# A change to a kernel

A Trainium2 kernel in raw Bass. Each change is traced through the code before it is run; then its result is given, and at the end why.

## The inputs

From the reference program:

~~~python
D_MODEL = 1024
BATCH = 1
SEQ = 256
DEPTH = 2
HEAD_DIM = 64
ROPE_THETA = 500000.0
ROPE_FRAC = 4
EPS = 1e-6
Q_BLOCK = 128
A_WIDTH = D_MODEL // 2
A_GROUPS = 4
A_GDIM = A_WIDTH // A_GROUPS
A_CHUNK = 128
B_HEADS = 8
B_QK_DIM = 32
B_V_DIM = 2 * B_QK_DIM
B_WIDTH = B_HEADS * B_V_DIM
C_WIDTH = D_MODEL // 2
C_KERNEL = 31
D_HEADS = 8
D_KV_GROUPS = 2
D_WIDTH = D_HEADS * HEAD_DIM
CMP_BLOCK = 32
CMP_STRIDE = 16
CMP_HIDDEN = 2 * HEAD_DIM
SLC_BLOCK = 64
SLC_TOPK = 16
WINDOW = 512
MEM_TOKENS = 256
M_HEADS = 4
M_WIDTH = M_HEADS * HEAD_DIM
MIX_WIDTH = A_WIDTH + B_WIDTH + M_WIDTH
EVEN_SPLITS = (A_WIDTH, A_WIDTH, A_WIDTH,
               2 * B_HEADS * B_QK_DIM, 2 * B_HEADS * B_QK_DIM, B_WIDTH, B_WIDTH,
               M_WIDTH, M_WIDTH)
ODD_SPLITS = (C_WIDTH, C_WIDTH, C_WIDTH,
              D_WIDTH, 6 * D_KV_GROUPS * HEAD_DIM, 3 * D_HEADS, D_WIDTH,
              M_WIDTH, M_WIDTH)
EVEN_IN = sum(EVEN_SPLITS)
ODD_IN = sum(ODD_SPLITS)
D_RNN = D_MODEL
def setup_inputs(seed=0):
    out = dict(first_inputs(seed))
    for name, value in second_inputs(seed + 1).items():
        if name != "x":
            out[name + "_2"] = value
    return out
def setup_inputs(seed=0):
    import zlib
    import numpy as np
    out = dict(_drawn_inputs(seed))
    spreads = {}
    factors = {'mem_norm': 7.841,
     'l0_a_vnorm': 4.243,
     'l0_b_qnorm': 2.963,
     'l0_b_knorm': 2.703,
     'l0_b_lk1': 2.986,
     'l0_b_lq2': 8.0,
     'l0_b_subln': 3.196,
     'l0_m_qnorm': 8.0,
     'l0_m_knorm': 8.0,
     'l1_c_conv_b': 3.689,
     'l1_c_norm': 3.106,
     'l1_d_qnorm': 7.143,
     'l1_d_knorm': 7.319,
     'l1_d_cmp_pos_k': 8.0,
     'l1_d_cmp_pos_v': 8.0,
     'l1_m_qnorm': 8.0,
     'l1_m_knorm': 8.0,
     'norm_mix_g_2': 2.896,
     'norm_ffn_g_2': 3.319,
     'lru_ba_2': 8.0,
     'lru_bx_2': 5.959,
     'kv_ada_b_2': 6.417,
     'kv_norm_g_2': 8.0,
     'mla_kv_latent_g_2': 8.0,
     'mla_q_latent_g_2': 8.0,
     'final_g_2': 2.812}
    for name, (base, spread) in spreads.items():
        noise = np.random.default_rng([zlib.crc32(name.encode()), seed]).standard_normal(out[name].shape)
        drawn = base * np.exp(spread * noise) if base else spread * noise
        out[name] = __import__('jax').numpy.asarray(drawn.astype(out[name].dtype))
    for name, factor in factors.items():
        out[name] = (out[name] * factor).astype(out[name].dtype)
    return out
~~~

## The kernel

This version passes the check below. Parts that the changes do not touch are left out, as marked.

~~~python
import math
from contextlib import ExitStack
import numpy as np
import concourse.bass as bass
from concourse import mybir
F32 = mybir.dt.float32
F32R = mybir.dt.float32r
I32 = mybir.dt.int32
U32 = mybir.dt.uint32
ALU = mybir.AluOpType
ACT = mybir.ActivationFunctionType
AX = mybir.AxisListType
P = 128
S = 256
NT = S // P
D = 1024
KD = D // P
# ... lines 18 to 66 left out
    def __call__(self, ins, sem=None, wait=True):
        sem = self.own if sem is None else sem
# ... lines 69 to 74 left out
def build(nc, I, out, upto=99):
    ctx = ExitStack()
    counts = {}
    lasting = lambda name: ctx.enter_context(nc.semaphore(name))
    of_stage, cleared = [], []
    def sem(name):
        of_stage.append(nc.alloc_semaphore(name))
        return of_stage[-1]
# ... lines 83 to 98 left out
    def place(name, shape, dt=F32, size=None):
        n = size or int(np.prod(shape[1:])) * 4
        t = nc.alloc_sbuf_tensor_at(name, list(shape), dt, offset=at[0])
# ... lines 102 to 109 left out
    iota = place("iota_row", [P, P])
    stats = place("stats", [P, 64])
    CS = place("silu_c", [P, KD])
    X = place("x_res", [P, NT, D])
# ... lines 114 to 117 left out
    GROW = place("gate_row", [P, D])
    TMP = place("gated", [P, 512])
    RINGS = at[0] = AUX + 4 * KD * S * 2
    HT = place("h_t", [P, KD, S])
    slot_e1 = place("slot_e1", [P, S])
    slot_e2 = place("slot_e2", [P, S])
    slot_g = place("slot_gate", [P, S])
# ... lines 125 to 135 left out
    assert WORK_END <= TOP, (WORK_END, TOP)
    slots = [nc.alloc_sbuf_tensor_at(f"panel{i}", [P, SLOT // 4], F32, offset=o)
             for i, o in enumerate((PANELS, PANELS + SLOT, WORK_END - SLOT))]
    MOD_RING = WORK_END - SLOT - 16384
    mod_ring = nc.alloc_sbuf_tensor_at("mod_ring", [P, 3, D], F32, offset=MOD_RING)
    CROW = nc.alloc_sbuf_tensor_at("silu_c_row", [P, D], F32, offset=MOD_RING + 12288)
    class Zone:
        def __init__(self):
            self.at, self.n, self.limit = WORK, 0, MOD_RING
        def __call__(self, name, shape, dt=F32):
            self.n += 1
            t = nc.alloc_sbuf_tensor_at(f"{name}_{self.n}", list(shape), dt, offset=self.at)
            self.at += (int(np.prod(shape[1:])) * 4 + 31) // 32 * 32
            assert self.at <= self.limit, (name, self.at, self.limit)
# ... lines 150 to 152 left out
    banks = [bank_pair[:, i, :] for i in range(2)] + [nc.alloc_psum_tensor(f"bank{i}", [P, 512], F32) for i in range(2, 8)]
# ... lines 154 to 173 left out
    pn["even_out"] = wide(I["l0_w_out"], KMIX, D)
# ... lines 175 to 183 left out
    pn["odd_out"] = wide(I["l1_w_out"], KMIX, D)
    lru_panels = lambda n0, groups: panel([rows_by_k(I["lru_w_in_2"][0], KD, n0, 512)], groups)
    pn["lru_rec"] = [lru_panels(D + 512 * i, 2) for i in range(2)]
# ... lines 187 to 191 left out
    pn["lru_out"] = wide(I["lru_w_out_2"][0], KD, D)
    pn["peer_q0"] = wide(I["peer_w_q_2"][0], KD, 2 * D)
# ... lines 194 to 201 left out
    pn["ukv"] = [panel([stacked(I["mla_w_uk_2"], 2, 0, D), stacked(I["mla_w_uv_2"], 2, 2, D)], 8)]
    pn["uq"] = [panel([rows_by_k(I["mla_w_uq_2"][0], 3, 0, MLA_HEADS * QK)], 6)]
    pn["mla_out"] = wide(I["mla_w_o_2"][0], KD, D)
    pn["peer_q1"] = wide(I["peer_w_q_2"][1], KD, 2 * D)
# ... lines 206 to 233 left out
    load_early = []
    def issue_early(sp):
        load_small(sp, load_early)
        load_early.clear()
    def bcast(vec):
        return vec.partition_broadcast(P)
    def keep_streaming(bank, n):
        for _ in range(n):
            nc.tensor.matmul(bank[:, 0:NVT * P], ident[:, :], COLS[:, :], start=True, stop=True, skip_group_check=True)
    class Stage:
        count = 0
    def stage():
        Stage.count += 1
        return Stage.count <= upto
    mod_tiles = [w[n0:n0 + P, :] for w, total in ((I["ada_w_2"][0], 6 * D), (I["ada_w_2"][1], 6 * D), (I["kv_ada_w_2"], 2 * D))
                 for n0 in range(0, total, P)]
# ... lines 250 to 256 stand in the diff
        def load(self, sp, steps):
            while self.loads < min((self.steps_planned + steps) // 2 + 3, self.total // 2):
                q = self.loads
                if q >= 3:
                    sp.wait_ge(mod_used, q - 2)
                sp.dma_start(mod_ring[:, q % 3, :], mod_tiles[q]).then_inc(mod_loaded[q % 3], 16)
                self.loads += 1
            self.steps_planned += steps
        def add(self, f, dve, steps):
            for _ in range(min(steps, self.total - self.steps)):
                q = self.steps // 2
                if self.steps % 2:
                    dve.wait_ge(mod_loaded[q % 3], 16 * (q // 3) + 16)
                    w = mod_ring[:, q % 3, :]
                    f(nc.vector.scalar_tensor_tensor(w, w, 1.0, CROW[:, :], ALU.mult, ALU.mult,
                                                     accum_out=MOD[:, q:q + 1]), mod_used)
                self.steps += 1
    modulation = Modulation()
    def project(name, lhs, evac, owner, K=KD, width=None, chunks=None, ahead=3, mod_steps=0,
# ... lines 276 to 287 left out
        plan = mod_steps if type(mod_steps) is list else [mod_steps] * len(todo)
        before = lambda j: m0 + sum(plan[:max(j, 0)])
# ... lines 290 to 622 left out
    def inverse_root(f, v, y, t, mean_done, root_done, eng, done=None):
# ... lines 624 to 628 left out
    def normed(xn, width=D):
# ... lines 630 to 681 left out
    def rows_at(offset):
        return nc.alloc_sbuf_tensor_at(f"normed_rows{Stage.count}", [P, NT, D], F32, offset=offset)
# ... lines 684 to 696 left out
    def transpose_all(pieces, loads=()):
# ... lines 698 to 703 left out
        with StageBlock() as block:
# ... lines 705 to 717 left out
            def body(eng, who, get):
                f = get.on(eng)
                for i, (dst, src) in enumerate(pieces):
# ... lines 721 to 724 left out
                    parts = dst if type(dst) is list else [(dst, 0, c)]
# ... lines 726 to 737 left out
    def group_norms(f, eng, ss, todo, mean_done, root_done, sq):
# ... lines 739 to 743 left out
        done = []
        for i in range(len(todo) + 2):
            if i < len(todo):
                src, _, _, d = todo[i]
                G = src.shape[1]
                assert G * d <= D // 2
                o = (i % 2) * (D // 2)
# ... lines 751 to 791 left out
    def ropes(f, eng, todo, half, tmp):
        before = None
        room = tmp.shape[1] // 2
        used = [0, 0]
        for i in range(len(todo) + 1):
            now = None
            if i < len(todo):
                x, cos, sin = todo[i]
                p, G, _ = x.shape
                assert 4 * G * half <= room
# ... lines 802 to 817 left out
    def attention(steps, score_banks=(0, 1, 6, 7), beside=None):
# ... lines 819 to 837 left out
        slot = lambda s, x: HT[:, (2 * s + x) % 8, :]
        with StageBlock() as block:
# ... lines 840 to 901 left out
            def _(dve):
# ... lines 903 to 905 left out
                def score(s, x):
# ... lines 907 to 912 left out
                    mask = w["mask"][x] if type(w["mask"]) is list else w["mask"]
# ... lines 914 to 1004 left out
    def pool_constants(f, pool, ident_ready):
# ... lines 1006 to 1014 left out
        f(nc.gpsimd.iota(iota[:, :], pattern=[[1, P]], base=0, channel_multiplier=0,
# ... lines 1016 to 1023 left out
    sq = nc.alloc_sbuf_tensor_at("squares_rows", [P, D], F32, offset=WORK + 18048)
    def first_block():
        if not stage():
            return
        memx = zone("mem_rows", [P, NT, D])
        xn = zone("normed", [P, NT, D])
# ... lines 1030 to 1048 left out
        with StageBlock() as block:
# ... lines 1050 to 1106 left out
            def _(act):
# ... lines 1108 to 1125 left out
                def copy(who, k):
# ... lines 1127 to 1130 left out
                    f(nc.scalar.activation(HT[:, k, :], banks[4 + k % 4][:, 0:S], ACT.Copy, scale=gain[:, k:k + 1]),
# ... lines 1132 to 1144 left out
                for q in range(2 * KD):
# ... lines 1146 to 1148 left out
                    if i == 0:
                        act.wait_ge(of_mem["copied_act" if k % 2 else "copied_dve"], k // 2 + 1)
                        nc.scalar.activation(HTH[:, k, :], HT[:, k, :], ACT.Copy).then_inc(src_high, 1)
# ... lines 1152 to 1168 left out
            def _(dve):
                f = dve_f.on(dve)
                v = nc.vector
                def mean(who):
# ... lines 1173 to 1179 left out
                    f(v.tensor_scalar(stats[:, c:c + NT], stats[:, c:c + NT], 1.0 / D, EPS, ALU.mult, ALU.add), done["mean"])
# ... lines 1181 to 1187 left out
                def copy(who, k):
# ... lines 1189 to 1193 left out
                    f(v.tensor_scalar(HT[:, k, :], banks[4 + k % 4][:, 0:S], gain[:, k:k + 1], None, ALU.mult),
# ... lines 1195 to 1205 left out
                for q in range(2 * KD):
# ... lines 1207 to 1209 left out
                    if i == 0:
                        dve.wait_ge(src_high, k + 1)
                        nc.vector.tensor_tensor(HTL[:, k, :], HT[:, k, :], HTH[:, k, :].bitcast(F32), ALU.subtract)\
# ... lines 1213 to 1272 left out
        def evac(f, who, i, t, bank, free, x_done=None):
# ... lines 1274 to 1307 left out
    def even_input():
# ... lines 1309 to 1326 left out
        room = HT[:, :, :].rearrange("p k s -> p (k s)")
# ... lines 1328 to 1453 left out
        with StageBlock() as block:
# ... lines 1455 to 1462 left out
            def _(dve):
# ... lines 1464 to 1467 left out
                for q, (i, k) in enumerate(slices):
                    if i == 0:
                        dve.wait_ge(src_high, k + 1)
                        nc.vector.tensor_tensor(HTL[:, k, :], HT[:, k, :], HTH[:, k, :].bitcast(F32), ALU.subtract)\
# ... lines 1472 to 1482 left out
                    while debt > 0:
# ... lines 1484 to 1494 left out
                        if type(got) is str:
# ... lines 1496 to 1499 left out
                for got in work:
                    if type(got) is str and got not in at:
# ... lines 1502 to 1506 left out
            def _(pe):
# ... lines 1508 to 1542 left out
                for q, (i, k) in enumerate(slices):
# ... lines 1544 to 1548 left out
                    if q == 0:
                        wait_panel(pe, ps[0])
                        for t in range(NT):
                            last = nc.tensor.matmul(acc_bank(g0 + t)[:, :], HT[:, 0, t * P:(t + 1) * P], slots[ps[0] % 3][:, 0:512],
# ... lines 1553 to 1571 left out
            def _(act):
# ... lines 1573 to 1623 left out
                for q, (i, k) in enumerate(slices):
# ... lines 1625 to 1639 left out
                    if i == 0:
                        nc.scalar.activation(HTH[:, k, :], HT[:, k, :], ACT.Copy).then_inc(src_high, 1)
# ... lines 1642 to 1743 left out
    def conv_tile(name, shape):
        nonlocal conv_room
        t = nc.alloc_sbuf_tensor_at(name, shape, F32, offset=conv_room)
        conv_room += int(np.prod(shape[1:])) * 4
        assert conv_room <= RINGS
# ... lines 1749 to 1775 left out
    def odd_input():
# ... lines 1777 to 1793 left out
        turned_act, turned_dve, _, turn_ahead, turn_behind = turned_rows(odd_rows, [(HT, C("l1_norm", 0, 8), None)])
# ... lines 1795 to 1798 left out
        with StageBlock() as block:
# ... lines 1800 to 1807 left out
            def _(pe):
# ... lines 1809 to 1879 left out
                for i, p in enumerate(ps):
# ... lines 1881 to 1883 left out
                    for t in range(NT):
                        j = 2 * i + t
                        wait_acc_free(pe, group(j))
                        for k in range(KD):
                            if j == 0:
                                turn_ahead(pe, k)
                            last = nc.tensor.matmul(acc_bank(group(j))[:, 0:n], HT[:, k, t * P:(t + 1) * P], w[:, k, :],
# ... lines 1891 to 2290 left out
    def lru_block():
# ... lines 2292 to 2300 left out
        assert gout == g0 + len(order)
# ... lines 2302 to 2310 left out
        turned_act, turned_dve, _, turn_ahead, turn_behind = turned_rows(lru_rows, [(HT, GM[:, 0, :], sh1)])
        with StageBlock() as block:
# ... lines 2313 to 2329 left out
            def _(pe):
                def wide_group(g, w, cols):
                    wait_acc_free(pe, g)
                    for h in range(2):
                        for k in range(KD):
                            if g == g0 and h == 0:
                                turn_ahead(pe, k)
                            last = nc.tensor.matmul(acc_bank(g)[:, h * S:(h + 1) * S],
                                                    w[:, k, cols + h * P:cols + h * P + P], HT[:, k, :],
# ... lines 2339 to 2532 left out
    def peer(l, q_name, rows_in, jobs_in, gate_cols, normed_at=None, gains=None):
# ... lines 2534 to 2540 left out
        IDX = zone("key_index", [P, H, 2, NT, TOPK], U32)
        IDF = zone("key_index_f", [P, H, 2, NT, TOPK])
        FULL = 4
        NC = FULL * TOPK + (TOPK - FULL) * (TOPK // FULL)
        CDF = zone("cand_decode_f", [P, 2, 2, NT * TOPK])
        CAND = zone("candidates", [P, 2, NT, NC])
        CV = zone("cand_values", [P, H, NT, TOPK])
        CI = zone("cand_index", [P, H, NT, TOPK], U32)
        CII = CI[:, :, :, :].bitcast(I32)
        CD = zone("cand_decode", [P, H, 4, NT * TOPK], I32)
        C12F = zone("cand_pair_f", [P, H, 2, NT * TOPK])
        EQ = zone("pick", [P, H, 2 * NT * TOPK, TOPK])
        EN = zone("expert_keys", [P, 3, NT, SLOTS])
        SUM = zone("gate_sums", [P, NT * H])
        UE = zone("early_u", [P, 3, D])
        UT_AT = RINGS + 36864
        ACTED = nc.alloc_sbuf_tensor_at(f"early_acted{l}", [P, EARLY, S], F32, offset=UT_AT)
        head = ROUTED - 1
        def head_products(lo, hi):
            for k in range(lo, hi):
                last = nc.tensor.matmul(banks[7][:, 0:S], UE[:, head % 3, k * P:(k + 1) * P], HT[:, k, :],
                                        start=(k == 0), stop=(k == KD - 1))
            return last
        v_loaded = [lasting(f"peer{l}_v_loaded{i}") for i in range(2)]
        v_high, v_low = lasting(f"peer{l}_v_high"), lasting(f"peer{l}_v_low")
        if stage():
            ps = pn[q_name]
            g0 = first_group[ps[0]]
            owners.extend("a" for _ in range(H))
            keys_loaded = small[0] + 16
            scored, sc_ready, keys_done, decode_in, decoded, exp_in, exp_out, high = (
                sem(f"peer{l}_{x}") for x in ("scored", "scores_copied", "keys_done", "pairs",
                                              "decoded", "shifted", "exped", "h_high"))
            early_loaded = [sem(f"peer{l}_early_u_loaded{i}") for i in range(3)]
            keys_copied = sem(f"peer{l}_keys_copied")
            turned_act, turned_dve, turned_there, turn_ahead, turn_behind = turned_rows(rows_in, jobs_in)
            early_acted, early_copied = sem(f"peer{l}_early_acted"), sem(f"peer{l}_early_copied")
            ranked, ranks_turned = sem(f"peer{l}_ranked"), sem(f"peer{l}_ranks_turned")
            HEAD_FIRST = 4
            with StageBlock() as block:
                @block.sync
                def _(sp):
# ... lines 2583 to 2585 left out
                    for n in range(ROUTED):
                        if n >= 3:
                            sp.wait_ge(early_acted, n - 2)
                        sp.dma_start(UE[:, n % 3, :], I["peer_u_2"][l][n * P:(n + 1) * P, :]).then_inc(early_loaded[n % 3], 16)
                @block.tensor
                def _(pe):
# ... lines 2592 to 2604 left out
                    for h in range(H):
# ... lines 2606 to 2608 left out
                        for half in range(2):
                            for k in range(KD):
                                if h == 0 and half == 0:
                                    turn_ahead(pe, k)
                                last = nc.tensor.matmul(acc_bank(g0 + h)[:, half * S:(half + 1) * S],
                                                        panel_block(slots[p % 3], h, half, k), HT[:, k, :],
# ... lines 2615 to 2621 left out
                    for n in range(ROUTED):
                        pe.wait_ge(early_loaded[n % 3], 16 * (n // 3) + 16)
                        if n == ROUTED - 1:
# ... lines 2625 to 2627 left out
                        for k in range(KD):
                            last = nc.tensor.matmul(banks[6 + n % 2][:, 0:S], UE[:, n % 3, k * P:(k + 1) * P], HT[:, k, :],
# ... lines 2630 to 2636 left out
                    pe.wait_ge(early_copied, ROUTED - 2)
                    head_products(0, HEAD_FIRST)
                @block.scalar
                def _(act):
                    f = act_f.on(act)
                    def copy_early(n):
                        act.wait_ge(early_acted, n + 1)
                        nc.scalar.activation(ACTED[:, n, :], banks[6 + n % 2][:, 0:S], ACT.Copy).then_inc(early_copied, 1)
# ... lines 2645 to 2651 left out
                    nc.scalar.activation(HTH[:, :, :], HT[:, :, :], ACT.Copy).then_inc(high, 1)
# ... lines 2653 to 2666 left out
                    for n in range(ROUTED - 2):
# ... lines 2668 to 2675 left out
                    copy_early(ROUTED - 2)
                    for i, slot in enumerate((slot_e1, slot_e2)):
# ... lines 2678 to 2689 left out
                def _(dve):
# ... lines 2691 to 2695 left out
                    f(v.tensor_tensor(HTL[:, :, :], HT[:, :, :], HTH[:, :, :].bitcast(F32), ALU.subtract), wait=False)
# ... lines 2697 to 2703 left out
                    for h in range(H + 2):
# ... lines 2705 to 2778 left out
                        if pairs:
                            dve.wait_ge(dve_order, done["pairs"])
                            n = 2 * NT * TOPK
                            v.tensor_tensor(EQ[:, e, :, :], C12F[:, e, :, :].rearrange("p i s -> p (i s)").unsqueeze(2)
                                            .broadcast_to([P, n, TOPK]),
                                            iota[:, 0:TOPK].unsqueeze(1).broadcast_to([P, n, TOPK]),
# ... lines 2785 to 2813 left out
                        sum_up(h)
                    gw = EN[:, 2, :, :].rearrange("p t (h k) -> p (t h) k", h=H)
                    dve.wait_ge(exp_out, 1)
                    f(v.tensor_reduce(SUM[:, :], gw, AX.X, ALU.add))
                    f(v.reciprocal(SUM[:, :], SUM[:, :]))
                    f(v.tensor_tensor(gw, gw, SUM[:, :].unsqueeze(2).broadcast_to([P, th, TOPK]), ALU.mult))
        NB = N_KEYS
        o = RINGS
        def ring(name, shape, dt=F32):
            nonlocal o
            t = nc.alloc_sbuf_tensor_at(f"{name}{l}", [P] + shape, dt, offset=o)
            o += int(np.prod(shape)) * 4
            assert o <= WORK
            return t
        VR, UR, AA = ring("v_ring", [2, D]), ring("u_ring", [2, D]), ring("activated", [2, S])
        WH, WL = ring("weighted_high", [S], F32R), ring("weighted_low", [S], F32R)
        VP = ring("v_parts", [2, 2, D], F32R)
# ... lines 2831 to 2840 stand in the diff
        CRAW = nc.alloc_sbuf_tensor_at(f"c_row{l}", [P, D], F32, offset=WORK + 3 * 4 * D)
# ... lines 2842 to 2848 stand in the diff
            plain, gated = sem(f"peer{l}_plain_onehots"), sem(f"peer{l}_gated")
            pool_hot, rows_copied = sem(f"peer{l}_pool_onehots"), sem(f"peer{l}_rows_copied")
            table_u = [sem(f"peer{l}_table_u_loaded{i}") for i in range(2)]
            table_acted, table_copied = sem(f"peer{l}_table_acted"), sem(f"peer{l}_table_copied")
            head_acted, head_copied = sem(f"peer{l}_head_acted"), sem(f"peer{l}_head_copied")
            gates_turned, gates_copied = sem(f"peer{l}_gates_turned"), sem(f"peer{l}_gates_copied")
            ACT_TOKENS = 2
# ... lines 2856 to 2862 stand in the diff
                if type(value) is not int or value > 0:
                    eng.wait_ge(s, value)
            def token(n, u):
                return slice(4 * n + u, 4 * n + u + 1) if type(n) is int else bass.ds(4 * n + u, 1)
            row = banks[4][:, 0:P]
            with StageBlock() as block:
                @block.sync
                def _(sp):
                    for n in range(EARLY - ROUTED):
                        if n >= 2:
                            sp.wait_ge(table_acted, n - 1)
                        sp.dma_start(UG[:, n % 2, :], I["peer_u_2"][l][(ROUTED + n) * P:(ROUTED + n + 1) * P, :])\
                            .then_inc(table_u[n % 2], 16)
                    sp.wait_ge(table_acted, EARLY - ROUTED)
                    for b in range(2):
                        sp.dma_start(VR[:, b, :], I["peer_v_2"][l][b * P:(b + 1) * P, :]).then_inc(v_loaded[b], 16)
                @block.vector
                def _(dve):
                    def step(n, s):
                        at_least(dve, built, n - R4 + 1)
                        rows = row.unsqueeze(1)
                        tok = slice(4 * n, 4 * n + ACT_TOKENS) if type(n) is int else bass.ds(4 * n, ACT_TOKENS)
                        nc.vector.tensor_tensor(O1[:, s, 0:ACT_TOKENS, :], rows.broadcast_to([P, ACT_TOKENS, P]),
                                                slot_e1[:, tok].unsqueeze(2).broadcast_to([P, ACT_TOKENS, P]),
                                                ALU.is_equal).then_inc(plain, 1)
                        tok = slice(4 * n, 4 * n + 4) if type(n) is int else bass.ds(4 * n, 4)
                        last = nc.vector.tensor_tensor(O2[:, s, :, :], rows.broadcast_to([P, 4, P]),
                                                       slot_e2[:, tok].unsqueeze(2).broadcast_to([P, 4, P]), ALU.is_equal)
                        if type(n) is int and n == 0:
                            dve.wait_ge(gates_copied, 1)
                        for u in range(ACT_TOKENS, ACT_TOKENS if s == POOL_TWO else POOL_TOKEN):
                            last = nc.vector.tensor_scalar(O1[:, s, u, :], row, slot_e1[:, token(n, u)],
                                                           slot_g[:, token(n, u)], ALU.is_equal, ALU.mult)
                        last.then_inc(hot, 1)
                    nc.vector.tensor_copy(row, iota[:, :]).then_inc(rows_copied, 1)
                    dve.wait_ge(rows_copied, 1)
                    for s in range(R4):
                        step(s, s)
                    with dve.Fori(1, S // 16) as i:
                        for s in range(R4):
                            step(R4 * i + s, s)
                    dve.wait_ge(v_high, 1)
                    nc.vector.tensor_tensor(VL[0], VR[:, 0, :], VH[0].bitcast(F32), ALU.subtract).then_inc(v_low, 1)
                @block.gpsimd
                def _(pool):
                    pool.wait_ge(gates_copied, 1)
# ... lines 2909 to 2915 stand in the diff
                            nc.gpsimd.tensor_scalar(O1[:, n % R4, ACT_TOKENS, :], iota[:, :], slot_e1[:, tok], slot_g[:, tok],
                                                    ALU.is_equal, ALU.mult).then_inc(pool_hot, 1)
                @block.tensor
                def _(pe):
                    def step(n, s):
                        pe.wait_ge(hot, n + 1)
                        pe.wait_ge(pool_hot, n + 1 + (n + R4 - POOL_TWO) // R4)
# ... lines 2923 to 2930 stand in the diff
                        last = nc.tensor.transpose(banks[5][:, t * P:(t + 1) * P], EN[:, 2, t, :], ident[:, :])
                    last.then_inc(gates_turned, 1)
                    head_products(HEAD_FIRST, KD).then_inc(head_acted, 1)
                    for n in range(S // 4):
                        step(n, n % R4)
                        if n < last_step and early_in(n + 1) > early_in(n):
                            b, k = divmod(early_in(n), KD)
                            if k == 0:
                                pe.wait_ge(table_u[b % 2], 16 * (b // 2) + 16)
                                if b >= 2:
                                    pe.wait_ge(table_copied, b - 1)
                                elif b:
                                    pe.wait_ge(head_copied, 1)
                            last = nc.tensor.matmul(banks[6 + b % 2][:, 0:S], UG[:, b % 2, k * P:(k + 1) * P], HT[:, k, :],
                                                    start=(k == 0), stop=(k == KD - 1))
                            if k == KD - 1:
                                last.then_inc(table_acted, 1)
                @block.scalar
                def _(act):
                    def gate(n, s):
                        act.wait_ge(plain, n + 1)
                        for u in range(ACT_TOKENS):
                            last = nc.scalar.activation(O1[:, s, u, :], O1[:, s, u, :], ACT.Copy, scale=slot_g[:, token(n, u)])
                        last.then_inc(gated, 1)
                    def store(n, s):
                        act.wait_ge(built, n + 1)
                        tok = slice(4 * n, 4 * n + 4) if type(n) is int else bass.ds(4 * n, 4)
                        nc.scalar.activation(G[:, :, tok], banks[s][:, :].rearrange("p (t e) -> p e t", t=4), ACT.Copy)\
                            .then_inc(stored, 1)
                    def copy_table(n):
                        act.wait_ge(table_acted, n + 1)
                        nc.scalar.activation(ACTED[:, ROUTED + n, :], banks[6 + n % 2][:, 0:S], ACT.Copy).then_inc(table_copied, 1)
                    act.wait_ge(gates_turned, 1)
                    nc.scalar.activation(slot_g[:, :], banks[5][:, 0:S], ACT.Copy).then_inc(gates_copied, 1)
                    act.wait_ge(gates_copied, 1)
                    gate(0, 0)
                    nc.scalar.activation(stats[:, 56 + l:57 + l], ident[:, 0:1], ACT.Gelu)
                    for n in range(1, S // 4):
                        gate(n, n % R4)
                        if n == 1:
                            act.wait_ge(head_acted, 1)
                            nc.scalar.activation(ACTED[:, head, :], banks[7][:, 0:S], ACT.Copy).then_inc(head_copied, 1)
                        store(n - 1, (n - 1) % R4)
                        if n - 2 in early_end:
                            copy_table(early_end.index(n - 2))
                        if n == S // 4 - R4:
                            act.wait_ge(v_loaded[0], 16)
                            nc.scalar.activation(VH[0], VR[:, 0, :], ACT.Copy).then_inc(v_high, 1)
                    store(S // 4 - 1, R4 - 1)
# ... lines 2980 to 2985 stand in the diff
            u_dram, v_dram = I["peer_u_2"][l], I["peer_v_2"][l]
            if l == 0:
                tile_loaded = [sem(f"late_tile_loaded{i}") for i in range(4)]
                tile_used, row_ready = sem("late_tile_used"), sem("late_row_ready")
                TILES = nc.alloc_sbuf_tensor_at("late_tiles", [P, 4, D], F32, offset=WORK)
                crow_loaded = small[0] + 16
                late = [[] for _ in range(NB)]
                for n in range(len(mod_tiles) - EARLY_TILES):
                    late[22 + 3 * n // 2].append(n)
                ROW_AT = 18
            def tiles_at(b):
                return late[b]
            end_at = [WORK + 32768]
            def end_tile(name, shape, dt=F32):
                t = nc.alloc_sbuf_tensor_at(f"{name}{l}", [P] + shape, dt, offset=end_at[0])
                end_at[0] += (int(np.prod(shape)) * 4 + 31) // 32 * 32
                return t
            DIAG, ONES, ROW = end_tile("gate_diag", [KD, P]), end_tile("gate_ones", [P]), end_tile("gate_columns", [D])
            GS, XN, FG = end_tile("gated_sum", [NT, 2, 512]), end_tile("final_rows", [NT, D]), end_tile("final_gain", [D])
            diag_ready, columns_ready, row_stored, gated_done, first_applied, x_dve, x_pool, squared = (
                sem(f"peer{l}_{x}") for x in ("diag_ready", "columns_ready", "row_stored", "sum_gated", "first_applied", "x_dve",
                                              "x_pool", "squared"))
            if l == 0:
                XN = rows_at(normed_at)
                end_act, end_dve = normed(XN)
            out_ready, out_done, mean_done, root_done = (
                sem(f"peer{l}_{x}") for x in ("out_ready", "out_stored", "end_mean", "end_root"))
            fg_there = small[0] + (32 if l == 0 else 16)
# ... lines 3014 to 3039 stand in the diff
                    if l == 0:
                        for b in range(EARLY + 2, NB):
                            if b == ROW_AT:
                                sp.wait_ge(w_full, 16)
                                load_small(sp, [(CRAW[:, :], bcast(I["c_2"][0]))])
                            step(b, b % 2)
                            for n in tiles_at(b):
                                if n == 3:
                                    sp.wait_ge(row_ready, 2)
                                if n < 4:
                                    sp.wait_ge(w_full, 4 * n + 4)
                                else:
                                    sp.wait_ge(tile_used, n - 3)
                                sp.dma_start(TILES[:, n % 4, :], mod_tiles[EARLY_TILES + n]).then_inc(tile_loaded[n % 4], 16)
                        sp.wait_ge(applied, NB)
                        load_panels(sp, pn["dkv"][0] + 2)
                    else:
                        with sp.Fori(EARLY // 2 + 1, NB // 2) as i:
# ... lines 3058 to 3066 left out
                def _(pe):
                    def act_on(b, k):
                        at_least(pe, summed, b - EARLY - 1)
                        pe.wait_ge(ut_low, b - EARLY + 1)
# ... lines 3071 to 3077 left out
                    def apply(b, k, final, opens=False):
                        pe.wait_ge(v_low, b + 1)
# ... lines 3080 to 3089 left out
                        last.then_inc(applied, 1)
                    def step(b, k, acts=True, final=False):
                        if acts:
                            act_on(b + 1, 1 - k)
                        apply(b, k, final, opens=type(b) is int and b == 0)
                    keep_streaming(banks[2], 2)
                    for b in range(EARLY):
                        step(b, b % 2, acts=b + 1 >= EARLY)
                    with pe.Fori(EARLY // 2, NB // 2 - 1) as i:
# ... lines 3099 to 3109 left out
                def pipeline(eng, split_u, split_v, other, first=lambda b, s: None, after=None, lead=EARLY, near_end=None):
                    other(0, 0)
                    def step(b, k, lap, more=True, others=True):
                        late_block = type(b) is not int or b + 1 >= EARLY
                        if more and (late_block or b + 2 >= EARLY):
                            split_u(b + 2, k, lap + 1)
                        if others:
                            if late_block:
                                first(b + 1, 1 - k)
                                split_v(b + 1, 1 - k, lap + k)
                                other(b + 1, 1 - k)
                            else:
                                other(b + 1, 1 - k)
                                split_v(b + 1, 1 - k, lap + k)
                    for b in range(lead):
                        step(b, b % 2, b // 2)
                    if after is None:
                        with eng.Fori(lead // 2, NB // 2 - 1) as i:
                            for k in range(2):
                                step(2 * i + k, k, i)
                    else:
                        for b in range(EARLY, NB - 2):
                            step(b, b % 2, b // 2)
                            after(b)
                    if near_end:
                        near_end()
                    for k in range(2):
                        step(NB - 2 + k, k, NB // 2 - 1, more=False, others=k < 1)
                @block.scalar
                def _(act):
                    def split_u(b, s, lap):
                        act.wait_ge(u_loaded[s], 16 * (lap - EARLY // 2) + 16)
# ... lines 3142 to 3152 stand in the diff
                        if type(b) is int and b < EARLY:
                            at_least(act, weighted, b - 1)
                            nc.scalar.activation(AA[:, s, :], ACTED[:, b, :], ACT.Gelu).then_inc(gelued, 1)
                            return
                        if l == 0 and type(b) is int and b == ROW_AT:
                            act.wait_ge(small_loaded, crow_loaded)
                            for i in range(2):
                                nc.scalar.activation(banks[i], CRAW[:, i * 512:(i + 1) * 512], ACT.Silu).then_inc(row_ready, 1)
                        act.wait_ge(summed, b - EARLY + 1)
                        nc.scalar.activation(AA[:, s, :], AA[:, s, :], ACT.Gelu).then_inc(gelued, 1)
                    pipeline(act, split_u, split_v, gelu, lead=EARLY if l else ROW_AT)
                    f = act_f.on(act)
                    for half in range(2):
                        act.wait_ge(columns_ready, half + 1)
                        nc.scalar.activation(ROW[:, half * 512:(half + 1) * 512], banks[half][:, :], ACT.Copy)\
                            .then_inc(row_stored, 1)
                    sqrt_table()
                    act.wait_ge(x_dve, 1)
                    act.wait_ge(x_pool, 1)
                    f(nc.scalar.activation(XN[:, 0, :], X[:, 0, :], ACT.Square, accum_out=stats[:, 0:1]), squared)
                    act.wait_ge(x_dve, 2)
                    f(nc.scalar.activation(XN[:, 1, 0:512], X[:, 1, 0:512], ACT.Square, accum_out=stats[:, 1:2]), squared)
                    if l == 0:
                        end_act(f, act)
                    else:
                        act.wait_ge(mean_done, 1)
                        f(nc.scalar.activation(stats[:, 4:4 + NT], stats[:, 0:NT], ACT.Sqrt), root_done)
                @block.gpsimd
                def _(pool):
                    f = pool_f.on(pool)
                    pool.wait_ge(gated_done, 2)
                    f(nc.gpsimd.tensor_tensor(X[:, 0, 512:1024], X[:, 0, 512:1024], GS[:, 0, 1, :], ALU.add), x_pool)
                @block.vector
                def _(dve):
                    f = dve_f.on(dve)
                    def split_u(b, s, lap):
# ... lines 3189 to 3196 stand in the diff
                    def split_v(b, s, lap):
                        dve.wait_ge(v_high, b + 1)
                        at_least(dve, applied, b - 1)
                        nc.vector.tensor_tensor(VL[s], v_slot(b, s)[0], VH[s].bitcast(F32), ALU.subtract)\
                            .then_inc(v_low, 1)
                    def sum_parts(b, s):
                        dve.wait_ge(acted, b - EARLY + 1)
                        at_least(dve, weighted, b - 1)
                        nc.vector.tensor_reduce(AA[:, s, :], banks[2 + s][:, :].rearrange("p (a s) -> p s a", a=2),
                                                AX.X, ALU.add).then_inc(summed, 1)
                    def weigh(b, s):
                        dve.wait_ge(gelued, b + 1)
                        g = G[:, b, :] if type(b) is int else G[:, bass.ds(b, 1), :].rearrange("p a s -> p (a s)")
                        nc.vector.tensor_tensor(AA[:, s, :], AA[:, s, :], g, ALU.mult).then_inc(w_full, 1)
                        dve.wait_ge(w_full, b + 1)
                        at_least(dve, applied, b - 1 if type(b) is int and b <= DEEP else b)
                        high, low = weights_at(b)
# ... lines 3214 to 3243 left out
                    for t in range(NT):
                        if t == 0:
                            dve.wait_ge(first_applied, 1)
                        else:
                            dve.wait_ge(applied, NB)
# ... lines 3249 to 3261 left out
                    else:
                        f(nc.vector.tensor_scalar(stats[:, 0:NT], stats[:, 0:NT], 1.0 / D, EPS, ALU.mult, ALU.add), mean_done)
# ... lines 3264 to 3281 left out
    latent_rows = peer(0, "peer_q0", peer_rows, [(HT, GM[:, 1, :], sh2)], g2, LATENT_ROWS_AT, latent_gains)
    assert modulation.steps == modulation.total or upto < 99
# ... lines 3284 to 3291 left out
    VN = zone("v_rows", [P, NT, D])
    QN = zone("q_rows", [P, NT, MLA_HEADS, QK])
    sq = zone("squares", [P, D])
# ... lines 3295 to 3310 left out
    def latent_input():
# ... lines 3312 to 3322 left out
        turned_act, turned_dve, _, turn_ahead, turn_behind = turned_rows(
            latent_rows, [(HKV, GM[:, 4, :], MOD[:, 96:104]), (HT, GM[:, 2, :], sh1)])
# ... lines 3325 to 3330 left out
        with StageBlock() as block:
# ... lines 3332 to 3338 left out
            def _(pe):
# ... lines 3340 to 3372 left out
                for t in range(NT):
                    rows(gq + t, lambda k: HT[:, k, t * P:(t + 1) * P], wq, Q_LORA)
# ... lines 3375 to 3382 left out
                wk = slots[pkv % 3][:, 0:4 * D].rearrange("p (k n) -> p k n", k=4)
# ... lines 3384 to 3398 left out
                for t in range(NT):
                    rows(gu + t, lambda k: QLT[:, k, t * P:(t + 1) * P], wu[:, :, D:], 512)
# ... lines 3401 to 3538 left out
    AO = QN[:, :, :, :].rearrange("p t h d -> p (t h d)")[:, 0:NT * D].rearrange("p (t n) -> p t n", t=NT)
# ... lines 3540 to 3544 left out
    def latent_output():
# ... lines 3546 to 3549 left out
        diag = nc.alloc_sbuf_tensor_at("latent_gate_diag", [P, KD, P], F32, offset=parts_end)
        ones = nc.alloc_sbuf_tensor_at("latent_ones", [P, P], F32, offset=parts_end + KD * P * 4)
# ... lines 3552 to 3573 left out
    peer(1, "peer_q1", peer_rows, [(HT, GM[:, 3, :], sh2)], g2)
# ... lines 3575 to 3594 left out
def kernel(**inputs):
# ... lines 3596 to 3623 left out
    out = nc.dram_tensor("out", (1, S, D), F32, kind="ExternalOutput").ap()
# ... lines 3625 to 3627 left out
~~~

## The check

Each version is built for the chip and then run in the instruction-level simulator with its race detector on. The run must end, and the outputs must be finite and agree with the reference within bounds. A version can fail by a data race, a semaphore race, a deadlock, NaN or inf, wrong values, a read of memory that it has not written, or a refusal by the build. The simulator fills memory that was never written with NaN and refuses most reads of bytes that still belong to an earlier tile.

## Change 1, to the kernel above

~~~diff
--- before.py
+++ after.py
@@ -250,7 +250,7 @@
     mod_loaded = [lasting(f"mod_tile_loaded{i}") for i in range(3)]
     mod_used = lasting("mod_tile_used")
     EARLY_TILES = 42
-    EARLY, ROUTED = 14, 10
+    EARLY, ROUTED = 16, 11
     class Modulation:
         steps, loads, steps_planned = 0, 0, 0
         total = 2 * EARLY_TILES
@@ -2831,10 +2831,12 @@
         VH, VL = ([VP[:, 1 - k, x, :] for k in range(2)] for x in range(2))
         assert o == UT_AT
         UTH, UTL = ring("u_t_high", [2, KD, P], F32R), ring("u_t_low", [2, KD, P], F32R)
-        WH2, WL2 = (nc.alloc_sbuf_tensor_at(f"weighted_{x}_early{l}", [P, S], F32R, offset=UT_AT + 14336 + 1024 * i)
+        WH2, WL2 = (nc.alloc_sbuf_tensor_at(f"weighted_{x}_early{l}", [P, S], F32R, offset=UT_AT + 1024 * i)
                     for i, x in enumerate(("high", "low")))
+        VX = nc.alloc_sbuf_tensor_at(f"v_apart{l}", [P, D], F32, offset=UT_AT + 4096)
         DEEP = 12
-        assert EARLY % 2 == 0 and DEEP % 4 == 0 and DEEP == EARLY - 2
+        APART = DEEP + 2
+        assert EARLY == 16 and DEEP == EARLY - 4
         def weights_at(b):
             return (WH2, WL2) if type(b) is int and b < DEEP and b % 2 else (WH, WL)
         G = nc.alloc_sbuf_tensor_at(f"gates{l}", [P, N_KEYS, S], F32, offset=WORK)
@@ -2842,7 +2844,6 @@
         R4 = 4
         O1 = nc.alloc_sbuf_tensor_at(f"onehot1_{l}", [P, R4, 4, P], F32, offset=PANELS)
         O2 = nc.alloc_sbuf_tensor_at(f"onehot2_{l}", [P, R4, 4, P], F32, offset=PANELS + R4 * 2048)
-        O1P = nc.alloc_sbuf_tensor_at(f"onehot1_pool_{l}", [P, R4, P], F32, offset=UT_AT + 14336)
         UG = nc.alloc_sbuf_tensor_at(f"table_u{l}", [P, 2, D], F32, offset=UT_AT - 8192)
         if stage():
             hot, built, stored = sem(f"peer{l}_onehots"), sem(f"peer{l}_built"), sem(f"peer{l}_stored")
@@ -2856,7 +2857,7 @@
             POOL_TOKEN = 3
             POOL_TWO = 1
             spread = KD * (EARLY - ROUTED)
-            last_step = 3 * S // 16
+            last_step = 54
             early_in = lambda n: n * spread // last_step
             early_end = [next(n for n in range(last_step) if early_in(n + 1) == KD * (b + 1)) for b in range(EARLY - ROUTED)]
             def at_least(eng, s, value):
@@ -2909,7 +2910,7 @@
                     for n in range(S // 4):
                         at_least(pool, built, n - R4 + 1)
                         tok = slice(4 * n + POOL_TOKEN, 4 * n + POOL_TOKEN + 1)
-                        nc.gpsimd.tensor_scalar(O1P[:, n % R4, :], iota[:, :], slot_e1[:, tok], slot_g[:, tok],
+                        nc.gpsimd.tensor_scalar(O1[:, n % R4, POOL_TOKEN, :], iota[:, :], slot_e1[:, tok], slot_g[:, tok],
                                                 ALU.is_equal, ALU.mult).then_inc(pool_hot, 1)
                         if n % R4 == POOL_TWO:
                             tok = slice(4 * n + ACT_TOKENS, 4 * n + ACT_TOKENS + 1)
@@ -2923,8 +2924,7 @@
                         pe.wait_ge(gated, n + 1)
                         at_least(pe, stored, n - R4 + 1)
                         for u in range(4):
-                            o1 = O1P[:, s, :] if u == POOL_TOKEN else O1[:, s, u, :]
-                            last = nc.tensor.matmul(banks[s][:, u * P:(u + 1) * P], O2[:, s, u, :], o1,
+                            last = nc.tensor.matmul(banks[s][:, u * P:(u + 1) * P], O2[:, s, u, :], O1[:, s, u, :],
                                                     start=True, stop=True)
                         last.then_inc(built, 1)
                     for t in range(NT):
@@ -2980,6 +2980,7 @@
         if stage():
             u_loaded = [sem(f"peer{l}_u_loaded{i}") for i in range(2)]
             v_deep = [sem(f"peer{l}_v_deep{i}") for i in range(2)]
+            v_apart = sem(f"peer{l}_v_apart")
             ut_high, ut_low, acted, summed, gelued, w_full, w_high, weighted, applied = (
                 sem(f"peer{l}_{x}") for x in ("ut_high", "ut_low", "acted", "summed", "gelued", "w_full", "w_high", "weighted",
                                               "applied"))
@@ -3014,26 +3015,35 @@
             def v_slot(b, k):
                 if type(b) is int and b < DEEP and b % 4 >= 2:
                     return UR[:, k, :], v_deep[k]
+                if type(b) is int and b == APART:
+                    return VX[:, :], v_apart
                 return VR[:, k, :], v_loaded[k]
-            def v_value(b, lap):
-                return 16 * (lap - DEEP // 4) + 16 if type(b) is not int or b >= DEEP else 16 * (b // 4) + 16
+            def v_value(b, lap, k):
+                if type(b) is int and b < DEEP:
+                    return 16 * (b // 4) + 16
+                if type(b) is int and b == APART:
+                    return 16
+                skipped = 1 if k == 0 and (type(b) is not int or b > APART) else 0
+                return 16 * (lap - DEEP // 4 - skipped) + 16
             def rows(b):
                 return slice(b * P, (b + 1) * P) if type(b) is int else bass.ds(b * P, P)
             with StageBlock() as block:
                 @block.sync
                 def _(sp):
                     def step(b, k):
-                        if type(b) is int and b < DEEP + 2:
-                            at_least(sp, v_low, b - 3)
+                        if type(b) is int and b < EARLY:
+                            at_least(sp, v_low, b - 1 if b > APART else b - 3)
+                            if b == APART:
+                                sp.wait_ge(gelued, 8)
                             slot, done = v_slot(b, k)
                             sp.dma_start(slot, v_dram[rows(b), :]).then_inc(done, 16)
                         else:
                             if type(b) is int and b < EARLY + 2:
-                                sp.wait_ge(v_low, b - 3)
+                                sp.wait_ge(v_low, DEEP)
                             else:
                                 sp.wait_ge(ut_low, b - EARLY - 1)
                             sp.dma_start(UR[:, k, :], u_dram[rows(b), :]).then_inc(u_loaded[k], 16)
-                            sp.wait_ge(v_low, b - 1)
+                            sp.wait_ge(v_low, b - 3 if type(b) is int and b == EARLY else b - 1)
                             sp.dma_start(VR[:, k, :], v_dram[rows(b), :]).then_inc(v_loaded[k], 16)
                     for b in range(2, EARLY + 2):
                         step(b, b % 2)
@@ -3142,11 +3152,15 @@
                         at_least(act, acted, b - EARLY - 1)
                         if type(b) is int and b < EARLY + 2:
                             act.wait_ge(gelued, 4 * (b - EARLY) + 4)
+                            if b == EARLY:
+                                act.wait_ge(applied, DEEP)
+                            else:
+                                act.wait_ge(v_low, APART + 1)
                         nc.scalar.activation(UTH[:, s, :, :].rearrange("p a b -> p (a b)"), UR[:, s, :], ACT.Copy)\
                             .then_inc(ut_high, 1)
                     def split_v(b, s, lap):
                         slot, done = v_slot(b, s)
-                        act.wait_ge(done, v_value(b, lap))
+                        act.wait_ge(done, v_value(b, lap, s))
                         at_least(act, applied, b - 1)
                         nc.scalar.activation(VH[s], slot, ACT.Copy).then_inc(v_high, 1)
                     def gelu(b, s):
@@ -3189,8 +3203,7 @@
                         dve.wait_ge(ut_high, b - EARLY + 1)
                         at_least(dve, acted, b - EARLY - 1)
                         if type(b) is int and b < EARLY + 2:
-                            dve.wait_ge(gelued, EARLY)
-                            at_least(dve, applied, DEEP * (b - EARLY))
+                            dve.wait_ge(gelued, 4 * (b - EARLY) + 12)
                         nc.vector.tensor_tensor(UTL[:, s, :, :].rearrange("p a b -> p (a b)"), UR[:, s, :],
                                                 UTH[:, s, :, :].rearrange("p a b -> p (a b)").bitcast(F32),
                                                 ALU.subtract).then_inc(ut_low, 1)
~~~

### Trace

1. Hunks in order.
 - `EARLY, ROUTED = 16, 11` (was 14, 10): `ACTED`, the `UE` ring loops, `head`, `early_acted`/`early_copied`, banks 6/7, the table loops.
 - `WH2`/`WL2` go to UT_AT+0 and +1024. `VX` is new at UT_AT+4096 (4096 bytes). `APART` = 14, and the assert now ties 16 to 12.
 - `O1P` goes; Pool writes `O1[:, n % R4, 3, :]`, and the matmul reads it.
 - `last_step` = 54 (was 48).
 - New semaphore `v_apart`. `v_slot`/`v_value` get block 14 and a skip on slot 0.
 - Sync `step`: waits for blocks up to 17.
 - Scalar `split_u` gains waits; `split_v` passes `s`. Vector `split_u` waits on `gelued` 12 and 16.

2. Sizes. `VR` 8192 + `UR` 8192 + `AA` 2048 + `WH`, `WL` 2048 + `VP` 16384 = 36864, so `assert o == UT_AT` holds. `ACTED` is 16 × 1024 = 16384 bytes, the same span as `UTH` + `UTL`, which pass `assert o <= WORK`. The removed `O1P` and the old `WH2` stood in its last 2048 bytes, so moving them is needed. `EARLY == 16` and `DEEP == 12` satisfy the new assert.

3. Early products, first stage: is bank parity kept? PE writes `banks[6 + n % 2]`. `head = ROUTED - 1` is now 10 (was 9). `head_products` writes the fixed `banks[7][:, 0:S]`, with `start=(k == 0)`.
 - Before: n=8 was in bank 6, n=7 in bank 7, head 9 in bank 7. The wait `pe.wait_ge(early_copied, ROUTED - 2)` asked for 8, meaning blocks 0 to 7 copied. Bank 7's last occupant, block 7, was out.
 - After: the copied blocks are 0 to 9, since Scalar runs `for n in range(ROUTED - 2)` (0 to 8) and then `copy_early(ROUTED - 2)` (9). Block 9 is odd, so it lies in bank 7. The wait asks for 9, which is reached by blocks 0 to 8. Block 8 is in bank 6. Nothing here asks for block 9's copy, which would be count 10.

4. Can anything else order that copy before `head_products(0, HEAD_FIRST)`? `copy_early(9)` does `act.wait_ge(early_acted, 10)`, then reads `banks[7][:, 0:S]` and increments `early_copied` to 10. PE finishes block 9, passes `early_copied >= 9`, and issues four matmuls over the same 256 columns. In-order PE writes put block 9's products before the head's, but Scalar's read has no place in that order. Sync's last UE load (n=10) waits only `early_acted` 8, so it gives no order either. The body of `if n == ROUTED - 1:` and the PE lines just before the wait are left out, and a rank transpose could sit there; no printed line shows Scalar's copy of block 9 preceding it. The Scalar copy stands after the left-out work of its loop.
 The stage-end boundary is too late: both accesses are in the same block.

5. Consequence of step 4. The first head matmul replaces block 9's bank 7 contents (it is a `start` matmul), while Scalar may be reading them or have yet to. The Trainium skill's page on PSUM says a TensorE write and a ScalarE read of one bank and quadrant at once are a collision that the hardware does not arbitrate, so software must guard by bank. If PE goes first, `ACTED[:, 9, :]` also holds partial head products. This is an unordered pair on bank 7.

6. Table stage. `spread` = 40; `early_in(n) = n*40//54`. `early_end`: (n+1)·40 ≥ 432 gives n=10, then 21, 32, 43, 53. `copy_table` runs at n = 12, 23, 34, 45, 55, all below 64. Blocks b=0..4 use banks 6,7,6,7,6; b=1 waits `head_copied`, b≥2 waits `table_copied` b-1. The head copy sits at n=1. These close. Sync waits `table_acted` 5 before loading `VR`, which lies on `HT` (both at RINGS), and `VH[0]` (on `UG` slot 0) is written at n=60 after that load. Closed.

7. Pool's move. Vector's loop covers token 2 only (`range(2, 3)`, or none at s=1), Scalar tokens 0 and 1, Pool token 3 and, at s=1, token 2. Pool waits `built` n-3 before reusing a slot; PE waits `pool_hot`. One writer per slice.

8. Aliases of `ACTED`.
 - `WH2`/`WL2` cover blocks 0 and 1; first written for block 1 after `gelued` 2. Fine.
 - `VX` covers 4 to 7; Sync waits `gelued` 8. Fine.
 - `UTH` slot 0 (blocks 0 to 3, `WH2`): `gelued` 4 and `applied` 12; the last `WH2` user is block 11. Slot 1 (blocks 4 to 7, `VX`): `gelued` 8 and `v_low` 15, and block 14's low follows its high.
 - `UTL`: blocks 8 to 11 and 12 to 15; `gelued` 12 and 16. Fine.

9. Loads. `VR[0]` holds 0, 4, 8, 12, 16: block 12 has lap 6, value 64; block 16 lap 8 with skip 1, value 80. `VR[1]` holds 1, 5, 9, 13, 15, 17: 13 gives 64, 15 (lap 7) gives 80, 17 gives 96. Reuse: 15 waits `v_low` 14 (block 13), 16 waits 13 (block 12), 17 waits 16 (block 15). `UR` for 16 and 17 waits 12, covering blocks 10 and 11. Each matches its count.

10. Cycles? Scalar's step 14 waits `applied` 12, whose highs it made by step 10; step 15 waits `v_low` 15, whose high came in step 13. Vector's `gelued` 16 comes from Scalar's step 14, where `other(15)` goes before `split_v`. Sync's `gelued` 8 needs no later load. No cycle.

11. Weighing. The deep-ring rework closes throughout. The parity change from ROUTED 10 to 11 leaves the wait one copy behind the bank that the head reuses: PE's bank 7 write and Scalar's `copy_early(9)` read are unordered by the printed lines. The race detector should meet it in the first peer stage, before values are compared. What could rescue it is an unseen wait in the omitted PE lines. The forecast is a data race on PSUM bank 7.

Verdict before the run: it fails with a data race (chance of passing: 10 in 100).

### Result

The version failed with a data race.

~~~text
PsumBankConflict: PSUM bank conflict (core 0): Activation READ(bank7) and the earlier PE WRITE(bank7) both use PSUM bank 7, partitions 0-31, and nothing orders them: the earlier instruction is PE instruction #1832 and engine Activation is only synchronized with PE instructions through #1824.
Prior Instruction I-6002 :  PE Matmult out=[dt.float32@bank7_set:[[512, 128], [1, 256]]] in=[dt.float32@h_t_60_set+768:[[2048, 128], [1, 256]], dt.float32@early_u_88_5646_set+1408:[[3072, 128], [1, 128]]] start_tensor_calc=False stop_tensor_calc=False tile_size=(128, 128) tile_position=(0, 0) 
Current Instruction I-6098 : ACT Activation wait:S[peer0_early_acted]>=10 out=[dt.float32@early_acted0_5647_set+2304:[[4096, 128], [1, 256]]] in=[dt.float32@bank7_set:[[512, 128], [1, 256]], 0, 1, 0] func=ActivationFunctionType.Copy  update:S[peer0_early_copied]++1
~~~

## Trying a fix

Steps 3 to 5 found this fault. PE #1832 is the fourth matmul of `head_products(0, HEAD_FIRST)` in bank 7; the Activation is `copy_early(9)`, waiting `peer0_early_acted` 10, synchronized only through #1824. The head must wait for copy count `ROUTED - 1`, which is 10.

~~~diff
--- before.py
+++ after.py
@@ -2635,5 +2635,5 @@
                             last = nc.tensor.transpose(banks[i][:, t * P:(t + 1) * P], EN[:, i, t, :], ident[:, :])
                         last.then_inc(ranks_turned, 1)
-                    pe.wait_ge(early_copied, ROUTED - 2)
+                    pe.wait_ge(early_copied, ROUTED - 1)
                     head_products(0, HEAD_FIRST)
                 @block.scalar
~~~

Count 10 comes only from `copy_early(9)`, the last early copy of the stage, so its read of bank 7 precedes the first head matmul. That copy needs `early_acted` 10, which PE signals earlier, so the printed lines show no cycle. The table stage and deep ring were counted through and close. What remains is a fault in a left-out line, such as another user of the bytes of `ACTED[:, 9, :]`; that risk is small. Chance of passing: 88 in 100.

The patched version passed the check.

The pass confirms that count 10 orders the read in `copy_early(9)` before the head's first write to bank 7; it was not run on a chip. The patch cures the fault. The overlap that it forbids, of the first four head products with that copy, is the fault itself, and it undoes no line of the change. Another place to mend, not run: issue all eight head products in the table stage, where the last four already stand.

## Why change 1 failed

The rule is in the Trainium skill's PSUM page: a TensorE write and a ScalarE read in one bank and quadrant at once collide without arbitration, so a semaphore has to order them. Before the change `head` was 9, the count waited for was 8, and it covered block 7, the previous user of bank 7. A chip is at risk of the collision error and a wrong block 9 (not run).

The trace in hindsight. The forecast was right, by the real cause. Steps 3 and 4 decided it, and they hold. Step 7's "One writer per slice" is false for tokens 0 and 1: Vector writes `O1[:, s, 0:ACT_TOKENS, :]` first and Scalar then scales it in place, ordered by `plain`, so the writes to those slices are still ordered.

Step 4 left open the PE lines not printed, and step 3's copy order in the Scalar loop rested partly on left-out lines. The message settles the first: no wait there orders the pair. It also shows that the read waits for `early_acted` 10. The patched version keeps the ring rework of steps 8 to 10 and passes, so under the check those closures hold.

To carry over. When a change alters the parity of a count that alternates two PSUM banks, recompute the bank of every product with a fixed bank, and check that its wait covers the copy of that bank's last occupant.
